# A change to a kernel

A Trainium2 kernel in Tile. Each change is traced through the code before it is run; then its result is given, and at the end why.

## The inputs

From the reference program:

~~~python
D_MODEL = 1024
BATCH = 1
SEQ = 128
DEPTH = 2
DEC_BATCH = 1
DEC_SEQ = 256
PAST_LEN = 128
GRID_W = 64
HEAD_DIM = 64
MIX_W = D_MODEL
SGU_W = MIX_W // 4
SGU_GROUPS = SGU_W // HEAD_DIM
SGU_CHUNK = 128
DIFF_HEADS = (MIX_W // 4) // HEAD_DIM
DIFF_DV = HEAD_DIM
DIFF_DQK = HEAD_DIM // 2
DIFF_SCALE = DIFF_DQK ** -0.5
GQA_HEADS = (MIX_W // 2) // HEAD_DIM
GQA_KV_HEADS = GQA_HEADS // 4
GQA_GROUP = GQA_HEADS // GQA_KV_HEADS
GQA_SCALE = HEAD_DIM ** -0.5
IN_SIZES = (SGU_W, SGU_W, DIFF_HEADS * 2 * DIFF_DQK, DIFF_HEADS * 2 * DIFF_DQK, DIFF_HEADS * DIFF_DV, GQA_HEADS * HEAD_DIM, GQA_KV_HEADS * HEAD_DIM, GQA_KV_HEADS * HEAD_DIM)
IN_W = 2 * SGU_W + 2 * DIFF_HEADS * 2 * DIFF_DQK + DIFF_HEADS * DIFF_DV + (GQA_HEADS + 2 * GQA_KV_HEADS) * HEAD_DIM
QBLOCK = 128
ADA_CHUNKS = 6
N_KEYS = 128
N_EXPERTS = N_KEYS * N_KEYS
PEER_HEADS = 8
PEER_TOPK = 16
PEER_QDIM = 128
PEER_HALF = PEER_QDIM // 2
TOKEN_BLOCK = 128
ROPE_THETA = 10000.0
EPS = 1e-6
~~~

The reference program's inputs, by name, type and shape:

~~~text
x_prompt: float32 [1, 128, 1024]
x_sample: float32 [1, 256, 1024]
cache_diff_k: float32 [1, 2, 128, 4, 2, 32]
cache_diff_v: float32 [1, 2, 128, 4, 64]
cache_gqa_k: float32 [1, 2, 128, 2, 64]
cache_gqa_v: float32 [1, 2, 128, 2, 64]
c: float32 [1, 1024]
c_ctx: float32 [1024]
ada_w: float32 [2, 1024, 6144]
ada_b: float32 [2, 6144]
norm1_g: float32 [2, 1024]
norm2_g: float32 [2, 1024]
w_in: float32 [2, 1024, 2048]
sgu_norm_g: float32 [2, 256]
sgu_w: float32 [2, 4, 128, 128]
sgu_b: float32 [2, 4, 128]
diff_lq1: float32 [2, 32]
diff_lk1: float32 [2, 32]
diff_lq2: float32 [2, 32]
diff_lk2: float32 [2, 32]
diff_subln_g: float32 [2, 64]
gqa_qnorm_g: float32 [2, 64]
gqa_knorm_g: float32 [2, 64]
w_out: float32 [2, 1024, 1024]
peer_wq: float32 [2, 1024, 1024]
peer_subkeys: float32 [2, 2, 128, 64]
peer_u: float32 [2, 16384, 1024]
peer_v: float32 [2, 16384, 1024]
final_g: float32 [1024]
~~~

## The kernel

This version passes the check below. Parts that the changes do not touch are left out, as marked.

~~~python
import math
from contextlib import ExitStack
import concourse.bass as bass
import concourse.tile as tile
from concourse import mybir
from concourse.masks import make_identity
from concourse._compat import with_exitstack
F32 = mybir.dt.float32
BF16 = mybir.dt.bfloat16
F16 = mybir.dt.float16
F32R = mybir.dt.float32r
I32 = mybir.dt.int32
U32 = mybir.dt.uint32
# ... lines 14 to 16 left out
D = 1024
KC = D // 128
DEPTH = 2
PAST = 128
NKEYS = 128
PH = 8
TOPK = 16
NSLOT = PH * TOPK
EPS = 1e-6
NEG = -3.0e38
# ... lines 27 to 33 stand in the diff
class Follow:
    def __init__(self, eng):
        self.eng, self.last = eng, None
    def __getattr__(self, name):
        f = getattr(self.eng, name)
        def g(*a, **k):
            self.last = f(*a, **k)
            for h in HOOK:
                h(self.last)
            return self.last
        return g
class Stream:
    def __init__(self, name, nb, row, blk0, past):
        self.name, self.nb, self.row, self.blk0, self.past = name, nb, row, blk0, past
        self.T = nb * 128
        self.NK = nb + (1 if past else 0)
        self.KT = self.NK * 128
@with_exitstack
def trunk_kernel(ctx, tc, xin, silu_c, wts, adab, ccol, crow, finalg, rope, ohc, io2, skt,
                 sgut, lkT, lv, ut, ug, vg, y, ck_d, cv_d, ck_g, cv_g):
    nc = tc.nc
    V, A, TE, SY, GP = nc.vector, nc.scalar, nc.tensor, nc.sync, nc.gpsimd
    cp = ctx.enter_context(tc.tile_pool(name="cp", bufs=1))
    pp = ctx.enter_context(tc.tile_pool(name="pp", bufs=1))
    sp = ctx.enter_context(tc.tile_pool(name="sp", bufs=2))
    gpool = ctx.enter_context(tc.tile_pool(name="gpool", bufs=1))
    sm = ctx.enter_context(tc.tile_pool(name="sm", bufs=4))
    dpool = ctx.enter_context(tc.tile_pool(name="dpool", bufs=2, space=bass.MemoryType.DRAM))
    V, TE, A, GP = Follow(V), Follow(TE), Follow(A), Follow(GP)
    cur = {}
    def bank(name):
        tag, n = cur["tags"][name]
        return cur["psum"].tile([128, 512], F32, tag=tag, name=name, bufs=n)
    def psum_phase(es, name, tags):
        cur["psum"] = es.enter_context(tc.tile_pool(name=name, bufs=1, space=bass.MemoryType.PSUM))
        cur["tags"] = {n: (t, k) for t, (k, names) in tags.items() for n in names}
    def evac(out, in_, scale=1.0):
        A.activation(out, in_, AF.Copy, scale=scale)
# ... lines 72 to 78 left out
    rows16 = cp.tile([128, 2, 16, 16], F16, name="rows16")
# ... lines 80 to 84 left out
    P = Stream("p", 1, 0, 0, False)
    S = Stream("s", 2, 1, 1, True)
    P.x = [xin[0]]
    S.x = [xin[1], xin[2]]
# ... lines 89 to 94 left out
    def transposes(cols):
        pt = bank("pt")
        for i, c in enumerate(cols):
            TE.transpose(pt[:, i * 128:(i + 1) * 128], c, ident)
        return pt
    class Layer:
        pass
    def new_layer(l):
        L = Layer()
        L.l = l
        L.lam_init = 0.8 - 0.6 * math.exp(-0.3 * l)
        L.modT = sp.tile([128, 4, KC, 2], F32, name="modT")
        L.cc = sp.tile([128, 20], F32, name="cc")
        A.dma_start(L.cc, ccol[l])
        L.grow = dpool.tile([2, 2, 128, 128], F32, name="grow")
        return L
    def ada_chunk(L, j, pieces):
        which, half = divmod(j, 2)
        ab = sm.tile([128, 128], F32, name="ab", bufs=2)
        A.dma_start(ab, adab[L.l, j])
        ps = bank("pada")
        k = 0
        for w in pieces:
            for kk in range(w.shape[1]):
                for q in range(4):
                    TE.matmul(ps[32 * q:32 * q + 32, 0:128], sT[:, k, :], w[:, kk, q * 128:(q + 1) * 128],
                              start=(k == 0), stop=(k == KC - 1), tile_position=(0, 32 * q))
                k += 1
        row = sm.tile([128, 128], F32, name="row", bufs=2)
        V.tensor_tensor(row, ps[:, 0:128], ab, op=ALU.add)
        if which in (2, 5):
            SY.dma_start(L.grow[which // 3, half], row)
            return
        pt = transposes([row])
        pv = pt[:, 0:128].rearrange("p (q r) -> p q r", r=32)[:, :, 0:2]
        m = {0: 0, 1: 1, 3: 2, 4: 3}[which]
        dst = L.modT[:, m, half * 4:(half + 1) * 4, :]
        if m % 2:
            g = L.cc[:, (m // 2) * 8 + half * 4:(m // 2) * 8 + half * 4 + 4]
            V.scalar_tensor_tensor(dst, pv, 1.0, g[:, :, None].to_broadcast([128, 4, 2]), op0=ALU.add, op1=ALU.mult)
        else:
            V.tensor_copy(dst, pv)
    def gate_half(L, which, half, row, gb):
        src = L.grow[which, half].rearrange("(q r) c -> q r c", r=32)[:, row, :]
        A.dma_start(gb.rearrange("p (q c) -> p q c", q=4), src[None].to_broadcast([128, 4, 128]))
    def gate_rows(L, which, row, gb):
        src = L.grow[which].rearrange("h (q r) c -> h q r c", r=32)[:, :, row, :]
        A.dma_start(gb.rearrange("p (h q c) -> p h q c", h=2, q=4), src[None].to_broadcast([128, 2, 4, 128]))
    class Retrieval:
        LAG = 4
        def __init__(self, l):
            self.l, self.n = l, 0
            self.dots, self.wgt = {}, {}
            self.acc = gpool.tile([128, D], F32, name="pacc")
        def gather(self, table, s, name, bufs):
            t = gpool.tile([128, D], F32, name=name, bufs=bufs)
            GP.indirect_dma_start(out=t, out_offset=None, in_=table[self.l],
                                  in_offset=bass.IndirectOffsetOnAxis(ap=P.ei[:, s:s + 1], axis=0))
            return t
        def slot_u(self, s):
            t = self.gather(ug, s, "ugt", NUG)
            if s % 4 == 0:
                self.d = sm.tile([128, 4], F32, name="dots")
            d = self.d
            junk = gpool.tile([128, D], BF16, name="junk")
            V.scalar_tensor_tensor(junk, t, 1.0, P.h2, op0=ALU.mult, op1=ALU.mult, accum_out=d[:, s % 4:s % 4 + 1])
            if s % 4 == 3:
                z = sm.tile([128, 4], F32, name="gz")
                V.tensor_tensor(z, d, d, op=ALU.mult)
                V.tensor_scalar(z, z, 0.044715, 1.0, op0=ALU.mult, op1=ALU.add)
                V.tensor_tensor(z, z, d, op=ALU.mult)
                A.activation(z, z, AF.Tanh, scale=math.sqrt(2.0 / math.pi))
                V.scalar_tensor_tensor(z, z, 1.0, d, op0=ALU.add, op1=ALU.mult)
                V.tensor_tensor(z, z, P.gate[:, s - 3:s + 1], op=ALU.mult)
                self.wgt[s // 4] = z
        def slot_v(self, s):
            t = self.gather(vg, s, "vgt", NVG)
            w = self.wgt[s // 4][:, s % 4:s % 4 + 1]
            if s == 0:
                V.tensor_scalar(self.acc, t, w, None, op0=ALU.mult)
            else:
                V.scalar_tensor_tensor(self.acc, t, w, self.acc, op0=ALU.mult, op1=ALU.add)
        def step(self):
            if self.n < NSLOT:
                self.slot_u(self.n)
            if self.LAG <= self.n < NSLOT + self.LAG:
                self.slot_v(self.n - self.LAG)
            self.n += 1
        def upto(self, n):
            while self.n < n:
                self.step()
    def chain(L, early_ada, Ln):
        l = L.l
        with ExitStack() as es:
            tp = es.enter_context(tc.tile_pool(name=f"tp{l}", bufs=1))
            psum_phase(es, f"pc{l}", {"sc": (3, ("sc", "pk")), "pt": (2, ("pt",)),
                                      "mm": (3, ("mm", "pm", "po", "pg", "pq", "pada"))})
            def s512(name="s512", w=512):
                t = tp.tile([128, 512], F32, tag="s512", name=name, bufs=9)
                return t[:, 0:w]
            def s384(name):
                return tp.tile([128, 384], F32, tag="s384", name=name, bufs=6)
            def wpiece(i, p, st, ll=l):
                t = tp.tile([128, 1024], F32, tag="w" + st.name, name="w", bufs=4 if st is P else 5)
                SY.dma_start(t, wts[ll, i, :, p * 1024:(p + 1) * 1024])
                return t
            def kpieces(i, st, ll=l):
                return [wpiece(i, p, st, ll).rearrange("p (k n) -> p k n", n=512) for p in range(4)]
            cr = tp.tile([128, NROW], F32, name="cr")
            A.dma_start(cr, crow[l].to_broadcast([128, NROW]))
            sgu = tp.tile([128, 4, 128], F32, name="sgu")
            A.dma_start(sgu, sgut[l])
            sk = tp.tile([128, 256], F32, name="sk")
            A.dma_start(sk, skt[l])
            lq = cr[:, 448:576].rearrange("p (a b d) -> p a b d", a=2, b=2)
            pr = sm.tile([128, 2, 32], F32, name="pr", bufs=1)
            V.tensor_tensor(pr, lq[:, :, 0, :], lq[:, :, 1, :], op=ALU.mult)
            sl_ = sm.tile([128, 2], F32, name="sl")
            V.tensor_reduce(sl_, pr, axis=AX.X, op=ALU.add)
            A.activation(sl_, sl_, AF.Exp)
            nlam = tp.tile([128, 1], F32, name="nlam")
            V.tensor_tensor(nlam, sl_[:, 1:2], sl_[:, 0:1], op=ALU.subtract)
# ... lines 217 to 226 stand in the diff
                    ss = sm.tile([128, 1], F32, name="ss")
                    A.activation(s512("junk").bitcast(BF16), xn, AF.Square, accum_out=ss)
                    r = rstd_of(ss, D, 1)
                    V.tensor_scalar(xn, xn, r, None, op0=ALU.mult)
                    for g in range(2):
                        pt = transposes([xn[:, k * 128:(k + 1) * 128] for k in range(4 * g, 4 * g + 4)])
                        for q in range(4):
                            k = g * 4 + q
                            o = hT[:, k, b * 128:(b + 1) * 128]
                            i = pt[:, q * 128:(q + 1) * 128]
                            sca = L.modT[:, 2 * n + 1, k, st.row:st.row + 1]
                            shi = L.modT[:, 2 * n, k, st.row:st.row + 1]
                            if q % 2:
# ... lines 240 to 245 stand in the diff
                pss = [bank("mm") for _ in blocks]
                for p in range(4):
                    for ps, b in zip(pss, blocks):
                        for kk in range(2):
                            k = 2 * p + kk
                            TE.matmul(ps, hT[:, k, b * 128:(b + 1) * 128], ws[p][:, kk, :],
                                      start=(k == 0), stop=(k == KC - 1))
                return pss
            def rope_to(out, x, nh, half, blk):
# ... lines 255 to 257 left out
                cos = ropet[:, blk, c0:c0 + half][:, None, :].to_broadcast([128, nh, half])
                sin = ropet[:, blk, c0 + half:c0 + 2 * half][:, None, :].to_broadcast([128, nh, half])
                t = s512("ropt", nh * 2 * half)
                tv = t.rearrange("p (h x d) -> p h x d", x=2, d=half)
                V.tensor_tensor(tv[:, :, 0, :], i[:, :, 1, :], sin, op=ALU.mult)
                V.tensor_tensor(tv[:, :, 1, :], i[:, :, 0, :], sin, op=ALU.mult)
                V.tensor_tensor(o[:, :, 0, :], i[:, :, 0, :], cos, op=ALU.mult)
# ... lines 265 to 267 left out
            def head_rstd(src, n):
# ... lines 269 to 271 left out
                V.tensor_reduce(ss[:, 0:n], sq.rearrange("p (h d) -> p h d", d=64), axis=AX.X, op=ALU.add)
                return rstd_of(ss[:, 0:n], 64, n)
            def qknorm(ps, n, gain, out):
                r = head_rstd(ps, n)
                ov = out.rearrange("p (h d) -> p h d", d=64)
                pv = ps.rearrange("p (h d) -> p h d", d=64)
                V.tensor_tensor(ov, pv, r[:, :, None].to_broadcast([128, n, 64]), op=ALU.mult)
                V.tensor_tensor(ov, ov, gain[:, None, :].to_broadcast([128, n, 64]), op=ALU.mult)
            def alloc_mix(st):
                n = st.name
                st.dqT = tp.tile([128, 2, st.T], F32, name=f"dqT{n}")
                st.dkT = tp.tile([128, 2, st.KT], F32, name=f"dkT{n}")
                st.gqT = tp.tile([128, 4, st.T], F32, name=f"gqT{n}")
                st.gkT = tp.tile([128, st.KT], F32, name=f"gkT{n}")
                st.v = tp.tile([128, st.NK, 384], F32, name=f"v{n}")
                st.mixT = tp.tile([128, KC, st.T], F32, name=f"mixT{n}")
                if st.past:
                    A.dma_start(st.dkT[:, :, st.T:], lkT[l, :, 0:2, :])
# ... lines 290 to 296 stand in the diff
                    ss = sm.tile([128, 1], F32, name="ss")
                    A.activation(sq, ga[:, 256:512], AF.Square, accum_out=ss)
                    r = rstd_of(ss, 256, 1)
                    av = s512("av", 256)
                    V.scalar_tensor_tensor(av, ga[:, 256:512], r, cr[:, 0:256], op0=ALU.mult, op1=ALU.mult)
                    pm = bank("pm")
                    for g in range(4):
                        c0 = min(64 * g, 128)
                        TE.matmul(pm[:, g * 128:(g + 1) * 128], sgu[:, g, :], av[:, c0:c0 + 128], start=True, stop=True)
                    am = s512("am", 256)
                    for g in range(4):
                        c0 = 64 * g - min(64 * g, 128)
                        V.scalar_tensor_tensor(am[:, g * 64:(g + 1) * 64], pm[:, g * 128 + c0:g * 128 + c0 + 64],
                                               L.cc[:, 16 + g:17 + g], ga[:, g * 64:(g + 1) * 64],
# ... lines 311 to 318 stand in the diff
                    else:
                        A.activation(dqk, ps, AF.Copy)
                        SY.dma_start(ck_d[l], dqk[:, 256:512])
                    pt = transposes([dqk[:, i * 128:(i + 1) * 128] for i in range(4)])
# ... lines 323 to 330 stand in the diff
                    if st.past:
                        gr = s512("gkr", 128)
                        rope_to(gr, gk, 2, 32, b)
                        gk = gr
                    else:
                        SY.dma_start(cv_d[l], st.v[:, 0, 0:256])
                        SY.dma_start(cv_g[l], st.v[:, 0, 256:384])
# ... lines 338 to 345 stand in the diff
                        gr = s512("gqr")
                        rope_to(gr, gq, 8, 32, b)
# ... lines 348 to 353 stand in the diff
                A.activation(e, ps[:, 0:st.KT], AF.Exp, bias=nm, accum_out=sums)
            def wT_of(st, w):
                pt = transposes([w[:, k * 128:(k + 1) * 128] for k in range(st.NK)])
                wT = s384("wT")
                evac(wT[:, 0:st.KT], pt[:, 0:st.KT])
                return wT
            def diff_head(st, b, h, po):
                sl = slice(b * 128, (b + 1) * 128)
                es_ = []
                sums = sm.tile([128, 2], F32, name="sums")
                for x in range(2):
                    f = (2 * h + x) * 32
                    a, off = f // 128, f % 128
                    ps = bank("sc")
                    TE.matmul(ps[:, 0:st.KT], st.dqT[off:off + 32, a, sl], st.dkT[off:off + 32, a, :],
                              start=True, stop=True, tile_position=(off, 0))
# ... lines 370 to 388 stand in the diff
                ob = s512("ob", 256)
                obv = ob.rearrange("p (h d) -> p h d", h=4)
                for h in range(4):
                    A.activation(obv[:, h, :], pv[:, h // 2, h % 2, h % 2, :], AF.Copy)
                r = head_rstd(ob, 4)
                for h in range(4):
                    V.scalar_tensor_tensor(obv[:, h, :], obv[:, h, :], r[:, h:h + 1], subg, op0=ALU.mult, op1=ALU.mult)
                pt = transposes([ob[:, 0:128], ob[:, 128:256]])
                evac(st.mixT[:, 2:4, sl], pt[:, 0:256].rearrange("p (a t) -> p a t", a=2))
            def gqa_head(st, b, h, po):
                sl = slice(b * 128, (b + 1) * 128)
                kv, a = divmod(h, 4)
                ps = bank("sc")
                TE.matmul(ps[:, 0:st.KT], st.gqT[kv * 64:kv * 64 + 64, a, sl], st.gkT[kv * 64:kv * 64 + 64, :],
                          start=True, stop=True, tile_position=(kv * 64, 0))
# ... lines 404 to 421 stand in the diff
                yield from merge([diff_head(st, b, h, po) for h in range(4)], 3)
                diff_out(st, b, po)
                pg = bank("pg")
                yield from merge([gqa_head(st, b, h, pg) for h in range(8)], 3)
                evac(st.mixT[:, 4:8, sl], pg.rearrange("p (a t) -> p a t", a=4))
            def merge(gens, width):
                gens, live = list(gens), []
                while gens or live:
# ... lines 430 to 441 stand in the diff
                st.xs[b] = t
            def wout(st, b):
                load_x(st, b)
                x = st.xs[b]
                for half in range(2):
                    hs = slice(half * 512, (half + 1) * 512)
# ... lines 448 to 454 stand in the diff
                SY.dma_start(xd, x)
                st.x[b] = xd
# ... lines 457 to 463 stand in the diff
                        TE.matmul(ps[:, 0:128], w[:, k, :], h2T[:, k, sl], start=(k == 0), stop=(k == KC - 1))
                    evac(qT[:, h, :], ps[:, 0:128])
            def top16(src, sv, si, tmp):
                V.max(sv[:, 0:8], src)
                V.max_index(si[:, 0:8], sv[:, 0:8], src)
                V.match_replace(tmp, sv[:, 0:8], src, NEG)
                V.max(sv[:, 8:16], tmp)
                V.max_index(si[:, 8:16], sv[:, 8:16], tmp)
            def peer_topk(st, b, qT, gscale):
                sv = tp.tile([128, PH, 2, 16], F32, name="sv")
                si = tp.tile([128, PH, 2, 16], U32, name="si")
# ... lines 475 to 495 stand in the diff
                gs = sm.tile([128, PH], F32, name="gs")
                V.tensor_reduce(gs, gate, axis=AX.X, op=ALU.add)
                V.reciprocal(gs, gs)
                V.tensor_scalar(gs, gs, gscale, None, op0=ALU.mult)
                V.tensor_tensor(gate, gate, gs[:, :, None].to_broadcast([128, PH, 16]), op=ALU.mult)
                pos = ti.rearrange("p h j -> p (h j)")
                pf = s512("pf", 128)
                V.tensor_copy(pf, pos)
                sh = s512("sh", 128)
                V.tensor_scalar(sh, pf, 56.0, 2.0, op0=ALU.is_ge, op1=ALU.mult)
                V.scalar_tensor_tensor(sh, pf, 40.0, sh, op0=ALU.is_ge, op1=ALU.add)
                shi = s512("shi", 128).bitcast(U32)
                V.scalar_tensor_tensor(shi, pf, 16.0, sh, op0=ALU.is_ge, op1=ALU.add)
                V.tensor_tensor(shi, c15, shi, op=ALU.logical_shift_right)
                V.tensor_tensor(shi, pos, shi, op=ALU.bitwise_and)
                key = s512("key", 128).bitcast(F16).rearrange("p (x n) -> p x n", x=2)
                V.tensor_copy(key[:, 0], pf)
                V.tensor_copy(key[:, 1], shi)
                val = s512("val", 128).bitcast(F16).rearrange("p (h x a) -> p h x a", h=PH, x=2)
                V.tensor_copy(val, si)
# ... lines 516 to 522 stand in the diff
                                    rows16[:, x, :, None, :].to_broadcast([128, 16, PH, 16]),
# ... lines 524 to 604 stand in the diff
        last = l == DEPTH - 1
        with ExitStack() as es:
            bp = es.enter_context(tc.tile_pool(name=f"bp{l}", bufs=1))
            psum_phase(es, f"pb{l}", {"acc": (4, ("acc",)), "pP": (2, ("pP",)), "pG": (2, ("pG", "pada", "pt"))})
            ohio = bp.tile([128, 128, 16], F16, name="ohio")
            SY.dma_start(ohio, io2)
            def raw(src):
                t = bp.tile([128, 1024], F32, tag="raw", name="raw", bufs=NRAW)
                SY.dma_start(t, src)
                return t
            def split(src):
                hi = bp.tile([128, 1024], F32R, tag="hl", name="hi", bufs=NHL)
                A.activation(hi, src, AF.Copy)
                lo = bp.tile([128, 1024], F32R, tag="hl", name="lo", bufs=NHL)
                V.tensor_tensor(lo, src, hi.bitcast(F32), op=ALU.subtract)
                return hi, lo
            G = {}
            def g_chunk(half, t0):
# ... lines 623 to 625 left out
                ts_ = slice(t0, t0 + 16)
# ... lines 627 to 636 left out
                for g in range(2):
                    ps = bank("pG")
# ... lines 639 to 646 left out
            def upass(c, uh, ul):
                ps = bank("pP")
# ... lines 649 to 662 left out
            def vpass(c, wh, wl, vh, vl):
                for tb in range(2):
                    for n, (a, b) in enumerate(((wh, vh), (wh, vl), (wl, vh))):
                        for half in range(2):
                            TE.matmul(acc[tb * 2 + half], a[:, tb * 128:(tb + 1) * 128], b[:, half * 512:(half + 1) * 512],
                                      start=(c == 0 and n == 0), stop=(c == NKEYS - 1 and n == 2))
            for t0 in range(0, S.T, 16):
                g_chunk(0, t0)
            prev = None
            for c in range(NKEYS + 1):
                if c < NKEYS:
# ... lines 674 to 676 left out
                    if prev is not None:
                        vpass(*prev)
                    prev = (c, *w, *v)
                    if 48 <= c < 64:
                        g_chunk(1, (c - 48) * 16)
# ... lines 682 to 688 stand in the diff
                gb = bp.tile([128, D], F32, tag="raw", name="gb", bufs=NRAW)
                gate_rows(L, 1, st.row, gb)
                x = bp.tile([128, D], F32, tag="raw", name="xr", bufs=NRAW)
                SY.dma_start(x, st.x[b])
                for src, hs in parts:
                    V.tensor_tensor(gb[:, hs], src, gb[:, hs], op=ALU.mult)
                V.tensor_tensor(x, x, gb, op=ALU.add)
                if not last:
                    xd = dpool.tile([128, D], F32, name=f"x2{st.name}{b}")
# ... lines 698 to 700 left out
                fg = bp.tile([128, D], F32, tag="raw", name="fg", bufs=NRAW)
                A.dma_start(fg, finalg.to_broadcast([128, D]))
                ss = sm.tile([128, 1], F32, name="ss")
                A.activation(gb, x, AF.Square, accum_out=ss)
                r = rstd_of(ss, D, 1)
                V.scalar_tensor_tensor(gb, x, r, fg, op0=ALU.mult, op1=ALU.mult)
                SY.dma_start(y[st.blk0 + b], gb)
            h0, h1 = slice(0, 512), slice(512, 1024)
# ... lines 709 to 711 left out
    L = new_layer(0)
    for l in range(DEPTH):
        Ln = new_layer(l + 1) if l + 1 < DEPTH else None
        R = chain(L, l == 0, Ln)
        experts(L, R)
        L = Ln
# ... lines 718 to 793 left out
~~~

## The check

Each version is built for the chip and then run in the instruction-level simulator with its race detector on. The run must end, and the outputs must be finite and agree with the reference within bounds. A version can fail by a data race, a semaphore race, a deadlock, NaN or inf, wrong values, a read of memory that it has not written, or a refusal by the build. The simulator fills memory that was never written with NaN and refuses most reads of bytes that still belong to an earlier tile. Tile gives a tile its slot at its first write; tiles of one tag take their slots in the order in which the code first writes them, while other ready work may be reordered; a deadlock over slots is found when the kernel is built. The race detector takes semaphore waits and drains, with what follows from them, as order. Queue order serves between TensorE's matmuls and transposes, except in the row-tile case below; on another engine it does not order a compute instruction's write after an earlier compute instruction's read, whatever the distance. It also counts as data races, when nothing orders them, two engines on one PSUM bank and 32-partition quadrant, reads included; two matmuls from different row tiles of one tiling mode into one bank and quadrant; and two Pool instructions in which different Q7 cores both read or both write the same 16 partitions, the cores being counted from each operand's start partition. A wait on an engine's compute instruction covers its earlier compute instructions. Most reads of SBUF or PSUM bytes last written under another tensor's name are refused, padding included.

## Change 1, to the kernel above

~~~diff
--- before.py
+++ after.py
@@ -27,7 +27,8 @@
 DSCALE = 32 ** -0.5
 GSCALE = 64 ** -0.5
 GSC = 16384.0
-NRAW, NHL, NG, NUG, NVG, EARLY = 4, 6, 5, 2, 3, 36
+NRAW, NHL, NG, NUG, NVG = 4, 6, 5, 2, 3
+EARLY, SLOT_COST, ADA_COST, S_START = (36, 36), 4.0, 10.0, (20.0, 8.0)
 CANDS = ((0, 1, 16, 0), (1, 1, 8, 16), (2, 2, 8, 24), (4, 4, 4, 40), (8, 8, 1, 56))
 NROW = 256 + 64 + 64 + 64 + 4 * 32
 HOOK = []
@@ -217,10 +218,10 @@
             V.tensor_scalar(nlam, nlam, -L.lam_init, None, op0=ALU.add)
             subg = tp.tile([128, 64], F32, name="subg")
             V.tensor_scalar(subg, cr[:, 256:320], 1.0 - L.lam_init, None, op0=ALU.mult)
-            def ada(js):
-                if early_ada:
-                    for j in js:
-                        ada_chunk(L, j, kpieces(j, P))
+            def ada(M, js, cost):
+                for j in js:
+                    ada_chunk(M, j, kpieces(j, P, M.l))
+                    yield cost
             def normed_T(st, n, hT, blocks):
                 for b in blocks:
                     xn = st.xs[b]
@@ -240,6 +241,7 @@
                                 A.activation(o, i, AF.Identity, bias=shi, scale=sca)
                             else:
                                 V.tensor_scalar(o, i, sca, shi, op0=ALU.mult, op1=ALU.add)
+                    yield 4
             def mm_tok(st, hT, i, blocks=None):
                 ws = kpieces(i, st)
                 blocks = range(st.nb) if blocks is None else blocks
@@ -290,7 +292,9 @@
                     A.dma_start(st.gkT[:, st.T:], lkT[l, :, 2, :])
                     A.dma_start(st.v[:, st.nb, :], lv[l])
             def proj0(st, hT):
-                for b, ps in enumerate(mm_tok(st, hT, 12)):
+                pss = mm_tok(st, hT, 12)
+                yield 7 * st.nb
+                for b, ps in enumerate(pss):
                     ga = s512("ga")
                     A.activation(ga, ps, AF.Gelu_apprx_tanh)
                     sq = s512("sq", 256)
@@ -311,8 +315,11 @@
                                                op0=ALU.add, op1=ALU.mult)
                     pt = transposes([am[:, 0:128], am[:, 128:256]])
                     evac(st.mixT[:, 0:2, b * 128:(b + 1) * 128], pt[:, 0:256].rearrange("p (a t) -> p a t", a=2))
+                    yield 2
             def proj1(st, hT):
-                for b, ps in enumerate(mm_tok(st, hT, 13)):
+                pss = mm_tok(st, hT, 13)
+                yield 7 * st.nb
+                for b, ps in enumerate(pss):
                     dqk = s512("dqk")
                     if st.past:
                         rope_to(dqk, ps, 16, 16, b)
@@ -323,8 +330,11 @@
                     sl = slice(b * 128, (b + 1) * 128)
                     A.activation(st.dqT[:, :, sl], pt[:, 0:256].rearrange("p (a t) -> p a t", a=2), AF.Copy, scale=DSCALE)
                     V.tensor_copy(st.dkT[:, :, sl], pt[:, 256:512].rearrange("p (a t) -> p a t", a=2))
+                    yield 2
             def proj2(st, hT):
-                for b, ps in enumerate(mm_tok(st, hT, 14)):
+                pss = mm_tok(st, hT, 14)
+                yield 7 * st.nb
+                for b, ps in enumerate(pss):
                     A.activation(st.v[:, b, :], ps[:, 0:384], AF.Copy)
                     gk = s512("gk", 128)
                     qknorm(ps[:, 384:512], 2, cr[:, 384:448], gk)
@@ -338,8 +348,11 @@
                         SY.dma_start(ck_g[l], gk)
                     pt = transposes([gk])
                     evac(st.gkT[:, b * 128:(b + 1) * 128], pt[:, 0:128])
+                    yield 2
             def proj3(st, hT):
-                for b, ps in enumerate(mm_tok(st, hT, 15)):
+                pss = mm_tok(st, hT, 15)
+                yield 7 * st.nb
+                for b, ps in enumerate(pss):
                     gq = s512("gq")
                     qknorm(ps, 8, cr[:, 320:384], gq)
                     if st.past:
@@ -348,6 +361,7 @@
                         gq = gr
                     pt = transposes([gq[:, i * 128:(i + 1) * 128] for i in range(4)])
                     evac(st.gqT[:, :, b * 128:(b + 1) * 128], pt.rearrange("p (a t) -> p a t", a=4), scale=GSCALE)
+                    yield 2
             def softmax_exp(st, ps, e, sums):
                 nm = sm.tile([128, 1], F32, name="nm")
                 V.tensor_reduce(nm, ps[:, 0:st.KT], axis=AX.X, op=ALU.max, negate=True)
@@ -370,19 +384,19 @@
                     e = s384("e")
                     softmax_exp(st, ps, e[:, 0:st.KT], sums[:, x:x + 1])
                     es_.append(e[:, 0:st.KT])
-                    yield
+                    yield 0.6
                 V.reciprocal(sums, sums)
                 V.tensor_tensor(sums[:, 1:2], sums[:, 1:2], nlam, op=ALU.mult)
                 V.tensor_scalar(es_[1], es_[1], sums[:, 1:2], None, op0=ALU.mult)
                 V.scalar_tensor_tensor(es_[0], es_[0], sums[:, 0:1], es_[1], op0=ALU.mult, op1=ALU.add)
-                yield
+                yield 0.6
                 wT = wT_of(st, es_[0])
-                yield
+                yield 0.6
                 c0 = 128 * (h // 2)
                 for k in range(st.NK):
                     TE.matmul(po[:, h * 128:(h + 1) * 128], wT[:, k * 128:(k + 1) * 128], st.v[:, k, c0:c0 + 128],
                               start=(k == 0), stop=(k == st.NK - 1))
-                yield
+                yield 0.6
             def diff_out(st, b, po):
                 sl = slice(b * 128, (b + 1) * 128)
                 pv = po.rearrange("p (a x y d) -> p a x y d", a=2, x=2, y=2)
@@ -404,18 +418,18 @@
                 e = s384("e")[:, 0:st.KT]
                 sums = sm.tile([128, 2], F32, name="sums")
                 softmax_exp(st, ps, e, sums[:, 0:1])
-                yield
+                yield 0.6
                 V.reciprocal(sums[:, 0:1], sums[:, 0:1])
                 V.tensor_scalar(e, e, sums[:, 0:1], None, op0=ALU.mult)
-                yield
+                yield 0.6
                 wT = wT_of(st, e)
-                yield
+                yield 0.6
                 x, hp = h % 2, h // 2
                 for k in range(st.NK):
                     TE.matmul(po[x * 64:x * 64 + 64, hp * 128:(hp + 1) * 128], st.v[:, k, 256 + kv * 64:256 + kv * 64 + 64],
                               wT[:, k * 128:(k + 1) * 128], start=(k == 0), stop=(k == st.NK - 1),
                               tile_position=(0, x * 64))
-                yield
+                yield 0.6
             def attention(st, b):
                 sl = slice(b * 128, (b + 1) * 128)
                 po = bank("po")
@@ -430,12 +444,24 @@
                     while gens and len(live) < width:
                         live.append(gens.pop(0))
                     for g in list(live):
-                        if next(g, live) is live:
+                        cost = next(g, None)
+                        if cost is None:
                             live.remove(g)
-                        yield
-            def drain(g):
-                for _ in g:
-                    pass
+                        else:
+                            yield cost
+            tasks = []
+            def spawn(g, at):
+                tasks.append([at, len(tasks), g])
+            def run_tasks():
+                live = tasks
+                while live:
+                    t = min(live, key=lambda t: (t[0], t[1]))
+                    cur["now"] = t[0]
+                    cost = next(t[2], None)
+                    if cost is None:
+                        live.remove(t)
+                    else:
+                        t[0] += cost
             def load_x(st, b):
                 t = tp.tile([128, D], F32, tag="x" + st.name, name="x", bufs=2 if st is P else 3)
                 SY.dma_start(t, st.x[b])
@@ -448,7 +474,7 @@
                     ps, = mm_tok(st, st.mixT, 16 + half, [b])
                     t = s512("wo")
                     gate_half(L, 0, half, st.row, t)
-                    yield
+                    yield 7
                     V.tensor_tensor(t, ps, t, op=ALU.mult)
                     V.tensor_tensor(x[:, hs], x[:, hs], t, op=ALU.add)
                 xd = dpool.tile([128, D], F32, name=f"x1{st.name}{b}")
@@ -457,7 +483,7 @@
             def peer_q(st, b, h2T, qT):
                 sl = slice(b * 128, (b + 1) * 128)
                 for h in range(PH):
-                    yield
+                    yield 1.8
                     w = wpiece(18 + h // 4, h % 4, st).rearrange("p (k n) -> p k n", n=128)
                     ps = bank("pq")
                     for k in range(KC):
@@ -475,21 +501,21 @@
                 ts_ = tp.tile([128, PH, 16], F32, name="ts")
                 ti = tp.tile([128, PH, 16], U32, name="ti")
                 for h in range(PH):
-                    yield
+                    yield 2
                     ps = bank("pk")
                     TE.matmul(ps[:, 0:256], qT[:, h, :], sk, start=True, stop=True)
                     for x in range(2):
                         top16(ps[:, x * 128:(x + 1) * 128], sv[:, h, x, :], si[:, h, x, :], s512("tmp", 128))
-                yield
+                yield 2
                 cand = s512("cand").rearrange("p (h c) -> p h c", h=PH)
                 for a0, na, nb, off in CANDS:
                     V.tensor_tensor(cand[:, :, off:off + na * nb].rearrange("p h (a b) -> p h a b", a=na),
                                     sv[:, :, 0, a0:a0 + na, None].to_broadcast([128, PH, na, nb]),
                                     sv[:, :, 1, None, 0:nb].to_broadcast([128, PH, na, nb]), op=ALU.add)
                 for h in range(PH):
-                    yield
+                    yield 0.7
                     top16(cand[:, h], ts_[:, h, :], ti[:, h, :], s512("tmp", 64))
-                yield
+                yield 2
                 gate = tp.tile([128, PH, 16], F32, name="gate") if st.past else pp.tile([128, PH, 16], F32, name="gateP")
                 V.tensor_tensor(gate, ts_, ts_[:, :, 0:1].to_broadcast([128, PH, 16]), op=ALU.subtract)
                 A.activation(gate, gate, AF.Exp)
@@ -516,7 +542,7 @@
                 V.tensor_tensor(val[:, :, 0, 1:16], si[:, :, 0, 1:16], si[:, :, 0, 0:15], op=ALU.subtract)
                 eo = tp.tile([128, 2, NSLOT], F32, name="eo")
                 for x in range(2):
-                    yield
+                    yield 2
                     eq = tp.tile([128, 16, NSLOT], F16, name="eq")
                     eqv = eq.rearrange("p a (h j) -> p a h j", h=PH)
                     V.tensor_tensor(eqv, key[:, x, None, :].rearrange("p o (h j) -> p o h j", h=PH).to_broadcast([128, 16, PH, 16]),
@@ -524,81 +550,71 @@
                                     op=ALU.is_equal if x else ALU.is_ge)
                     V.tensor_tensor(eqv, eqv, val[:, :, x].rearrange("p h a -> p a h")[:, :, :, None].to_broadcast([128, 16, PH, 16]),
                                     op=ALU.mult)
-                    yield
+                    yield 2
                     for w in (8, 4, 2):
                         V.tensor_tensor(eq[:, 0:w], eq[:, 0:w], eq[:, w:2 * w], op=ALU.add)
                     V.tensor_tensor(eo[:, x], eq[:, 0], eq[:, 1], op=ALU.add)
                 return gate.rearrange("p a b -> p (a b)"), eo
             R = None
-            def run(st, ada_js):
+            R = Retrieval(l)
+            def stream(st, ada_js):
                 st.xs = {}
-                st.q_done = None
                 for b in range(st.nb):
                     load_x(st, b)
-                ada(ada_js[0])
+                yield from ada(L, ada_js[0], 4)
                 alloc_mix(st)
                 hT = tp.tile([128, KC, st.T], F32, name=f"hT{st.name}")
-                normed_T(st, 0, hT, range(st.nb))
+                yield from normed_T(st, 0, hT, range(st.nb))
                 for pj in (proj0, proj1, proj2, proj3):
-                    pj(st, hT)
-                ada(ada_js[1])
-                h2T = tp.tile([128, KC, st.T], F32, name=f"hT{st.name}")
+                    yield from pj(st, hT)
+                yield from ada(L, ada_js[1], 4)
+                st.h2T = tp.tile([128, KC, st.T], F32, name=f"hT{st.name}")
                 if st.past:
                     st.hh = pp.tile([128, KC, st.T], F32R, name="hh")
                     st.hl = pp.tile([128, KC, st.T], F32R, name="hl")
                     st.i12 = pp.tile([128, 2, st.T], F16, name="i12")
                     st.gg = pp.tile([128, 2, st.T], F16, name="gg")
-                def post(b):
-                    sl = slice(b * 128, (b + 1) * 128)
-                    yield from wout(st, b)
-                    ada(ada_js[2])
-                    normed_T(st, 1, h2T, [b])
-                    yield
-                    qT = tp.tile([128, PH, 128], F32, name="qT", bufs=2)
-                    yield from peer_q(st, b, h2T, qT)
-                    if b == 1:
-                        st.q_done = TE.last.ins
-                    ada(ada_js[3])
-                    if not st.past:
-                        st.h2 = pp.tile([128, D], F32, name="h2")
-                        for g in range(2):
-                            pt = transposes([h2T[:, g * 4 + q, :] for q in range(4)])
-                            evac(st.h2[:, g * 512:(g + 1) * 512], pt)
-                        st.gate, eo = yield from peer_topk(st, 0, qT, 0.5)
-                        ef = tp.tile([128, NSLOT], F32, name="ef")
-                        V.scalar_tensor_tensor(ef, eo[:, 0], float(NKEYS), eo[:, 1], op0=ALU.mult, op1=ALU.add)
-                        st.ei = pp.tile([128, NSLOT], I32, name="ei")
-                        V.tensor_copy(st.ei, ef)
-                        return
-                    A.activation(st.hh[:, :, sl], h2T[:, :, sl], AF.Copy)
-                    V.tensor_tensor(st.hl[:, :, sl], h2T[:, :, sl], st.hh.bitcast(F32)[:, :, sl], op=ALU.subtract)
-                    gate, eo = yield from peer_topk(st, b, qT, GSC)
-                    pt = transposes([eo[:, 0], eo[:, 1], gate])
-                    V.tensor_copy(st.i12[:, :, sl], pt[:, 0:256].rearrange("p (a t) -> p a t", a=2))
-                    V.tensor_copy(st.gg[:, 0, sl], pt[:, 256:384])
-                    V.tensor_tensor(st.gg[:, 1, sl], pt[:, 256:384], st.gg[:, 0, sl], op=ALU.subtract)
-                drain(attention(st, 0))
-                if st.nb == 1:
-                    drain(post(0))
-                else:
-                    def second():
-                        yield from attention(st, 1)
-                        yield from post(1)
-                    def rest():
-                        js = list(range(12)) if Ln is not None else []
-                        for _ in merge([post(0), second()], 2):
-                            if js and st.q_done is not None:
-                                with tc.issue_after(st.q_done):
-                                    ada_chunk(Ln, js[0], kpieces(js.pop(0), P, Ln.l))
-                            yield
-                        for j in js:
-                            ada_chunk(Ln, j, kpieces(j, P, Ln.l))
-                    for i, _ in enumerate(rest()):
-                        if i % 3 == 2:
-                            R.upto(min(EARLY, R.n + 1))
-            run(P, ((0, 1, 2, 3), (4, 5), (6, 7, 8, 9), (10, 11)))
-            R = Retrieval(l)
-            run(S, ((), (), (), ()))
+                yield from block(st, 0, ada_js)
+            def block(st, b, ada_js):
+                sl = slice(b * 128, (b + 1) * 128)
+                yield from attention(st, b)
+                if b + 1 < st.nb:
+                    spawn(block(st, b + 1, ada_js), cur["now"])
+                yield from wout(st, b)
+                yield from ada(L, ada_js[2], 4)
+                yield from normed_T(st, 1, st.h2T, [b])
+                qT = tp.tile([128, PH, 128], F32, name="qT", bufs=2)
+                yield from peer_q(st, b, st.h2T, qT)
+                yield from ada(L, ada_js[3], 4)
+                if not st.past:
+                    st.h2 = pp.tile([128, D], F32, name="h2")
+                    for g in range(2):
+                        pt = transposes([st.h2T[:, g * 4 + q, :] for q in range(4)])
+                        evac(st.h2[:, g * 512:(g + 1) * 512], pt)
+                    st.gate, eo = yield from peer_topk(st, 0, qT, 0.5)
+                    ef = tp.tile([128, NSLOT], F32, name="ef")
+                    V.scalar_tensor_tensor(ef, eo[:, 0], float(NKEYS), eo[:, 1], op0=ALU.mult, op1=ALU.add)
+                    st.ei = pp.tile([128, NSLOT], I32, name="ei")
+                    V.tensor_copy(st.ei, ef)
+                    spawn(early(), cur["now"])
+                    if Ln is not None:
+                        spawn(ada(Ln, range(12), ADA_COST), cur["now"])
+                    return
+                A.activation(st.hh[:, :, sl], st.h2T[:, :, sl], AF.Copy)
+                V.tensor_tensor(st.hl[:, :, sl], st.h2T[:, :, sl], st.hh.bitcast(F32)[:, :, sl], op=ALU.subtract)
+                gate, eo = yield from peer_topk(st, b, qT, GSC)
+                pt = transposes([eo[:, 0], eo[:, 1], gate])
+                V.tensor_copy(st.i12[:, :, sl], pt[:, 0:256].rearrange("p (a t) -> p a t", a=2))
+                V.tensor_copy(st.gg[:, 0, sl], pt[:, 256:384])
+                V.tensor_tensor(st.gg[:, 1, sl], pt[:, 256:384], st.gg[:, 0, sl], op=ALU.subtract)
+            def early():
+                while R.n < EARLY[l]:
+                    R.step()
+                    yield SLOT_COST
+            first = ((0, 1, 2, 3), (4, 5), (6, 7, 8, 9), (10, 11)) if early_ada else ((), (), (), ())
+            spawn(stream(P, first), 0.0)
+            spawn(stream(S, ((), (), (), ())), S_START[l])
+            run_tasks()
             return R
     def experts(L, R):
         l = L.l
@@ -682,7 +698,7 @@
                     if not 48 <= c < 64:
                         k = c if c < 48 else c - 16
                         with tc.issue_after(V.last.ins):
-                            R.upto(EARLY + -(-(NSLOT + R.LAG - EARLY) * (k + 1) // (NKEYS - 16)))
+                            R.upto(EARLY[l] + -(-(NSLOT + R.LAG - EARLY[l]) * (k + 1) // (NKEYS - 16)))
                 if c == NKEYS:
                     vpass(*prev)
             def update(st, b, parts):
~~~

### Trace

1. The hunks in order.
 - Constants: `EARLY` becomes a pair; `SLOT_COST`, `ADA_COST` and `S_START` are new.
 - `ada` becomes a generator with the layer as an argument (tags `wp`, `ab`, `row`, bank `pada`).
 - `normed_T` yields 4 per block.
 - `proj0`..`proj3` call `mm_tok`, yield `7 * st.nb` with their `mm` banks held, then yield 2 per block.
 - The heads yield 0.6 (tag `s384`, banks `sc`, `pt`, `po`, `pg`).
 - `merge` passes costs on; `spawn` and `run_tasks` replace `drain`.
 - `wout` yields 7, `peer_q` 1.8; `peer_topk` yields 2, 0.7 and 2 (tags `sv`, `si`, `ts`, `ti`, `eq`, `eo`, `s512`, bank `pk`).
 - `stream`, `block` and `early` replace `run`; P and S are now issued interleaved. `issue_after(st.q_done)` goes.
 - `experts` indexes `EARLY[l]`.

2. Scheduler rule. `t = min(live, key=lambda t: (t[0], t[1]))` runs the task with the smallest clock, and `t[0] += cost` advances it. Code order is therefore fixed by the printed costs. Within one tag first writes follow code order, so a tag is safe if, at each first write in code order, fewer than `bufs` earlier tiles still have accesses to come.

3. Clock of P in layer 0 (`first` is the full tuple, start 0).
 - `ada` 4 x 4 gives 16, `normed_T` 20, four projections of 7 + 2 give 56, `ada` 2 x 4 gives 64.
 - Attention: 4 diff heads of 5 yields and 8 gqa heads of 4 make 52 x 0.6 = 31.2, so 95.2.
 - `wout` 14 gives 109.2, `ada` 16 gives 125.2, `normed_T` 129.2.
 - `peer_q` 8 x 1.8 gives 143.6, `ada` 8 gives 151.6, where `peer_topk` is entered.

4. Clock of S in layer 0 (start 20, empty `ada`).
 - Two `normed_T` yields give 28; four projections of 14 + 2 + 2 give 100; attention of block 0 ends at 131.2, where block 1 is spawned.
 - Block 0: `wout` 145.2, `normed_T` 149.2, `peer_q` 163.6, where `peer_topk` is entered.

5. Do the `mm` banks (3) run out? At 28 S holds two `proj0` banks; at 29 P takes one for `proj1`, making 3. At 42 S has `pss[1]` left once Gelu has read `pss[0]`, P holds its `proj2` bank, and `pm` makes 3. At 56 and 60 S holds two for `proj1` and `pada` is the third. From 64 P's `po` stands beside S's two. At 82 S takes two beside `pg`. At 95.2 `pg` is evacuated before `wout` takes a bank. After 131.2 there is one for S block 0's `wout`, one for block 1's `po` and one transient. The maximum is 3, so this tag fits.

6. `s384` (6) and `sums` (4). Three diff heads in lockstep hold two `e` tiles each, which is 6. P's attention lies in 64..95.2, S block 0's in 100..131.2, block 1's in 131.2..162.4. In layer 1 P's lies in 40..71.2 and S begins at 88. No two overlap, and 6 with 3 `sums` fit.

7. `qT` has `bufs=2` and three users. P's is last read at `h` = 7 of its top-k; S block 0's is first written at 151. Block 1 has attention to 162.4, `wout` to 176.4, `normed_T` to 180.4 and its first write at 182.2, when P's is finished. At most two are live.

8. Who shares `sv`, `si`, `ts`, `ti`? `sv = tp.tile([128, PH, 2, 16], F32, name="sv")` stands in a pool opened with `bufs=1`, with no override and the same name for P and S. Before the change `run(P, ...)` was drained before S began, so P and S could not overlap here. That separation is removed. Do their live ranges overlap in code order now?

9. P enters at 151.6. The loop does `yield 2` before its body, so `h` = 0 runs at 153.6, `h` = 5 at 163.6, `h` = 6 at 165.6, `h` = 7 at 167.6. `cand` reads `sv` at 169.6. Eight yields of 0.7 reach 175.2, a yield of 2 reaches 177.2, where `V.tensor_copy(val, si)` and the subtraction read `si`. So P's `sv` has accesses until 169.6 and its `si` until 177.2.

10. S block 0 enters at 163.6, yields 2, and runs `h` = 0 at 165.6: `top16(ps[:, x * 128:(x + 1) * 128], sv[:, h, x, :], ...)`, whose `V.max(sv[:, 0:8], src)` is the first write of S's `sv`. P's `h` = 7 (four `V.max` into P's `sv`) and its `cand` come later in code order. The one slot of `sv` is still P's. The gap is 2 units for `h` = 7 and 4 for `cand`, so a tie at 165.6 does not decide it.

11. Could the build run P's `h` = 7 ahead of S's blocked work, since other ready work may be reordered? The bank is not the obstacle: S's `pk` holds one of three `sc` slots, and P can have another. The scratch is. Each call takes `s512("tmp", 128)`, first written by `V.match_replace(tmp, sv[:, 0:8], src, NEG)`, and tag `s512` is shared by both streams. S's `h` = 0 `tmp` tiles precede P's `h` = 7 `tmp` tiles in code order, so they must be first written earlier. S's `match_replace` reads S's `sv`, which needs the slot.

12. The cycle: S's `sv` waits for the release of P's `sv`; that release waits for P's `h` = 7 `match_replace` and for `cand`; P's `tmp` and `cand` come after S's `tmp` in tag `s512`; S's `tmp` waits for S's `sv`. No count of free `s512` slots breaks it, because the order within the tag holds P back. `si` closes the same cycle, as P's `si` is read at 177.2.

13. Remaining places. `early` is spawned only after `V.tensor_copy(st.ei, ef)`, so the gathers have their indices. `R.n` stops at 36 and `experts` continues from `EARLY[l]`. `pacc` is first written at slot 0 of its layer, after the earlier layer's use in code order. `ada(Ln, ...)` uses tag `wp` after P's own pieces are done. None is met before step 12.

14. Layer 1 for comparison: P enters top-k at 103.6 and reads `si` last at 129.2; S block 0 ends attention at 119.2 and reaches its top-k at 151.6. There the order is safe, but layer 0 comes first.

15. Forecast: the single-slot `sv`/`si` tiles of `peer_topk` are claimed by S block 0 in the middle of P's loop in layer 0, and the shared `s512` order closes the wait into a cycle. The order is fixed when the kernel is traced, so it is met on every schedule, at the build, before any numerical fault can show. A deadlock over slots is expected.

Verdict before the run: it deadlocks (chance of passing: 6 in 100).

### Result

The version deadlocked.

~~~text
DeadlockException: Deadlock detected!
Tile ab_3146 (needed by I-3147, InstDMACopy from kernel.py::41) is waiting for a slot of tag 'ab' (without tag= or offset=, a tile's tag is its name) of pool 'sm' (bufs=2); all of that tag's slots are held by ab_2791, ab_2981.
Tile w_2973 (needed by I-2974, InstDMACopy from kernel.py::200) is waiting for a slot of tag 'wp' of pool 'tp0' (bufs=4); all of that tag's slots are held by w_2783, w_2785, w_2787, w_2789.
Tile sv_2425 (needed by I-2446, InstMax from kernel.py::41) is waiting for a slot of tag 'sv' (without tag= or offset=, a tile's tag is its name) of pool 'tp0' (bufs=1); all of that tag's slots are held by sv_2160.
Tile pk_2512 (needed by I-2513, InstMatmult from kernel.py::41) is waiting for a slot of tag 'sc' of pool 'pc0' (bufs=3); all of that tag's slots are held by pk_2443, pk_2457, pk_2471.
Tile w_2915 (needed by I-2916, InstDMACopy from kernel.py::200) is waiting for a slot of tag 'ws' of pool 'tp0' (bufs=5); all of that tag's slots are held by w_2711, w_2744, w_2831, w_2861, w_2903.
If the tiles on a line above must be live at the same time, raise bufs= for their tag or give some of them another tag.
  line 803, in kernel: with tile.TileContext(nc) as tc:
~~~

## Trying a fix

Steps 10 and 12 found this. `sv_2160`, which holds the only `sv` slot of `tp0` (`bufs=1`), is P's. `sv_2425`, needed by the `InstMax` I-2446, is S block 0's. The `ab`, `wp`, `sc` and `ws` lines queue behind that cycle. `si` needs the same repair.

~~~diff
--- before.py
+++ after.py
@@ -497,6 +497,6 @@
                 V.max_index(si[:, 8:16], sv[:, 8:16], tmp)
             def peer_topk(st, b, qT, gscale):
-                sv = tp.tile([128, PH, 2, 16], F32, name="sv")
-                si = tp.tile([128, PH, 2, 16], U32, name="si")
+                sv = tp.tile([128, PH, 2, 16], F32, name="sv", tag="sv" if st.past else f"dqT{st.name}")
+                si = tp.tile([128, PH, 2, 16], U32, name="si", tag="si" if st.past else f"dkT{st.name}")
                 ts_ = tp.tile([128, PH, 16], F32, name="ts")
                 ti = tp.tile([128, PH, 16], U32, name="ti")
~~~

P's `sv` and `si` take the slots of its `dqTp` and `dkTp`, last read in attention by 95.2; each is 1024 bytes per partition, so no space is added. S keeps its own slots: block 1 writes at 196.8, after block 0's last reads at 181.6 and 189.2. P leaves `ts`, `ti` at 177.2 and `eq`, `eo` at 185.2, before S needs them. The risk is a left-out allocation or a later bank or slot cycle hidden so far; a pass is likelier. Chance of passing: 81 in 100.

The patched version passed the check.

The pass shows that slots for P's `sv` and `si` apart from S's are enough for the build to order the kernel. The patch cures the fault for the check and keeps the interleaving; it gives up nothing of the change. P's reused slots are ordered behind attention reads that precede top-k anyway. A later `S_START` might also separate the uses, but it moves the other clocks. The `si` part was not tested alone, nor was the patched version run on a chip.

## Why change 1 failed

The rule is that tiles of one tag are first written in code order, and that a slot is free again only after the last use of the tile in it. S's first write of `sv` thus waits for P's last use, and this becomes a deadlock where that use in turn waits for S. Code order comes from the clocks in `run_tasks`. The `s512` link that keeps P from finishing first follows from the same rule; the message lists no `s512` wait. Before the change `run(P, ...)` stood before `run(S, ...)`, so the uses never interleaved.

On a chip. The build stops while the instructions are being ordered, so no program exists and nothing reaches a chip.

The trace in hindsight. Steps 8 to 12 decided it: the single slot, the clocks and the `s512` order that closes the cycle. The first run settles the `sv` wait. The `s512` link is still inferred, since no listed tile has that tag, and the `si` wait is not listed either. Step 12 is too quick in saying that `si` closes the same cycle: S's first `match_replace` reads `sv` and not `si`, so the `si` slot alone does not hold back S's first `tmp` tile. The pass of the patched version, which leaves every clock and the `s512` tag as they were, agrees with the `mm` counts of step 5 and with the view that the other listed waits were consequences.

To carry over. When two streams that ran one after the other are interleaved by a cost clock, find for each tag they share the first writes at which `bufs` earlier tiles still have uses to come in code order. With `bufs=1` this compares the second stream's first write with the first stream's last use. Then check whether another shared tag's order, or anything else that waits for that write, keeps those uses from running first.
